# A change to a kernel

A Trainium2 kernel in raw Bass. Each change is traced through the code before it is run; then its result is given, and at the end why.

## The inputs

From the reference program:

~~~python
D_MODEL = 1024
BATCH = 1
SEQ = 256
DEPTH = 2
N_META = 16
GRID_W = 64
BLOCK = 128
FRONT_PAD = BLOCK - N_META
EPS = 1e-6
D_FF = 4 * D_MODEL
A_HEADS = 4
A_DK = 128
A_DV = 128
A_CHUNK = 64
A_CONV = 5
A_QKW = A_HEADS * A_DK
A_VW = A_HEADS * A_DV
B_HEADS = 8
B_KV = 2
B_HD = 64
B_WIN = 128
B_QW = B_HEADS * B_HD
B_KVW = B_KV * B_HD
C_HEADS = 8
C_KV = 2
C_HD = 128
C_QW = C_HEADS * C_HD
C_KVW = C_KV * C_HD
ROPE_THETA = 10000.0
MIX_AB = A_VW + B_QW
AB_SIZES = (A_QKW, A_QKW, A_VW, A_VW, 2 * A_HEADS, 2 * A_HEADS, B_QW, B_KVW, B_KVW)
IN_AB = sum(AB_SIZES)
IN_C = C_QW + 2 * C_KVW
N_MEM = 256
NEG_INF = -1e30
HEAD_DIM = 64
ROPE_DIM = HEAD_DIM // 4
ROPE_THETA_2 = 500000.0
A_HEADS_2 = 8
A_WIDTH = A_HEADS_2 * HEAD_DIM
MOBA_BLOCK = 256
MOBA_TOPK = 3
MOBA_QCHUNK = 32
B_GROUPS = 8
B_WIDTH = B_GROUPS * HEAD_DIM
GMLP_CHUNK = 128
GLA_HEADS = 4
GLA_DK = (D_MODEL // 2) // GLA_HEADS
GLA_DV = D_MODEL // GLA_HEADS
GLA_LOWRANK = 16
GLA_TAU = 16.0
GLA_CHUNK = 64
def setup_inputs(seed=0):
    out = dict(first_inputs(seed))
    for name, value in second_inputs(seed + 1).items():
        if name != "x":
            out[name + "_2"] = value
    return out
def setup_inputs(seed=0):
    import zlib
    import numpy as np
    out = dict(_drawn_inputs(seed))
    spreads = {}
    factors = {'attn_norm_g': 3.498,
     'a_out_norm_g': 5.881,
     'b_q_norm_g': 8.0,
     'b_k_norm_g': 8.0,
     'b_sink': 8.0,
     'c_q_norm_g': 8.0,
     'c_k_norm_g': 8.0,
     'norm_mix_2': 3.08,
     'norm_mem_q_2': 8.0,
     'norm_mem_kv_2': 8.0,
     'norm_ffn_2': 3.991,
     'ev_q_gain_2': 8.0,
     'ev_k_gain_2': 8.0,
     'ev_b_s_2': 8.0,
     'ev_ln_g_2': 8.0,
     'ev_ln_b_2': 8.0,
     'od_b_g_2': 8.0,
     'od_o_gain_2': 7.978,
     'xa_q_gain_2': 8.0,
     'xa_k_gain_2': 8.0}
    for name, (base, spread) in spreads.items():
        noise = np.random.default_rng([zlib.crc32(name.encode()), seed]).standard_normal(out[name].shape)
        drawn = base * np.exp(spread * noise) if base else spread * noise
        out[name] = jnp.asarray(drawn.astype(out[name].dtype))
    for name, factor in factors.items():
        out[name] = (out[name] * factor).astype(out[name].dtype)
    return out
~~~

## The kernel

This version passes the check below. Parts that the changes do not touch are left out, as marked.

~~~python
from contextlib import ExitStack
import numpy as np
import concourse.bass as bass
from concourse import mybir
F32, F32R, I32 = mybir.dt.float32, mybir.dt.float32r, mybir.dt.int32
ALU, ACT, AX = mybir.AluOpType, mybir.ActivationFunctionType, mybir.AxisListType
P = 128
D = 1024
KD = D // P
NMETA, SEQ, GRID_W = 16, 256, 64
T = NMETA + SEQ
REAL = slice(NMETA, T)
TILES = [(0, NMETA), (NMETA, NMETA + P), (NMETA + P, T)]
WINDOW = 128
BLOCK = 512
HALF = BLOCK // 2
# ... lines 17 to 25 left out
TILE = 64
# ... lines 27 to 69 left out
    for level in range(LEVELS):
# ... lines 71 to 86 left out
class Phase:
    def __init__(self, first, blocks, up=None, down=None, token_blocks=(), done=None):
        self.first, self.blocks, self.n, self.up, self.down = first, blocks, len(blocks), up, down
        self.token_blocks, self.done = token_blocks, done
def weight_plan(w):
    phases, at = {}, 0
    def cols(x, c, width=BLOCK, rows=slice(None), into=0):
        return (into, width, x[rows, c:c + width].rearrange("(k p) n -> p k n", p=P))
    def add(name, blocks, **more):
        nonlocal at
        phases[name] = Phase(at, blocks, **more)
        at += len(blocks)
    x = w["w_in_ab"][0]
# ... lines 100 to 106 stand in the diff
        blocks = [[(0, BLOCK, up[0])]]
        for i in range(N_UNITS):
            if i + 1 < N_UNITS:
                blocks.append([(0, BLOCK, up[i + 1])])
            blocks.append([(None, 0, down[i])])
        add(f"mlp{layer}", blocks, up=up, down=down)
    relu_mlp(0)
    x = w["w_qkv_c"][0]
    add("c_kv", [[cols(x, 1024)]], done=(1, 2, 4, 4))
    add("c_q", [[cols(x, c)] for c in (0, BLOCK)])
    add("c_out", [[cols(w["w_out_c"][0], c)] for c in (0, BLOCK)])
    relu_mlp(1)
    def second(layer):
# ... lines 120 to 128 left out
        gu, down = w["ffn_w_gu_2"][layer], w["ffn_w_down_2"][layer]
# ... lines 130 to 149 left out
def program(nc, w, out):
    phases, n_blocks = weight_plan(w)
    (_, C), (_, E) = shape_constants()
    (cw, ew) = (sum(n for _, n in C.values()), sum(n for _, n in E.values()))
    with ExitStack() as ctx:
        def sb(name, shape, dtype=F32):
            return ctx.enter_context(nc.sbuf_tensor(name, shape, dtype))
        def sem(name):
            return ctx.enter_context(nc.semaphore(name))
        raw = sb("raw", [P, 2, KD, BLOCK])
        w_hi = sb("w_hi", [P, 4, KD * P], F32R)
        w_lo = sb("w_lo", [P, 4, KD * P], F32R)
        hidden = sb("hidden", [P, KD, T])
# ... lines 163 to 165 left out
        a_hi, a_lo = sb("a_hi", [P, KD, T], F32R), sb("a_lo", [P, KD, T], F32R)
# ... lines 167 to 178 left out
        tile_bank = [ctx.enter_context(nc.psum_tensor(f"ps{i}", [P, 512], F32)) for i in range(4)]
        score_banks = ctx.enter_context(nc.psum_tensor("ps45", [P, 2, 512], F32))
        b4, b5 = score_banks[:, 0], score_banks[:, 1]
        b6, b7 = (ctx.enter_context(nc.psum_tensor(f"ps{i}", [P, 512], F32)) for i in (6, 7))
# ... lines 183 to 221 left out
        CHAINS = ((2, 1), (1, 0), (1, 1), (2, 0))
        FIRST = ((0, 0), (0, 1))
# ... lines 224 to 258 left out
        gu, gv, gt = area(mx, 7168, 4, SEQ), area(mx, 8192, 2, BLOCK), area(mx, 9216, 2, BLOCK)
# ... lines 260 to 278 left out
        tile_summed, tile_read = sem("tile_summed"), sem("tile_read")
# ... lines 280 to 296 left out
        M = {n: sem(n) for n in (
            "ab_turned ab_turn_read conv_done d_blocks d_copied d_cum d_cum_read d_diff d_dm d_egr d_first d_gate_exp d_gates d_gk d_kdec "
            "d_kn d_kq d_n d_nn d_o1 d_o d_o_read d_qe d_rows d_s d_s_kept d_s_read d_tiles d_turned d_v d_vnew d_w d_w_copied d_wk "
            "d_wk_copied d_x d_x5 d_x6 d_xt d_y d_yt f_ready f_t f_w f_w_copied f_x f_xt f_y "
            "q_meta sink_meta d_sq d_qsum d_rs d_normed g_ln g_mixed g_n g_read g_sq g_stat gelu kv_dup l_att l_attc l_e1 l_exp l_gate l_ks "
            "l_q l_qc l_qx l_off l_offc l_low l_lowc l_w_high l_w_low l_o l_oc l_qk l_scan rope_angle rope_sin silu_done silu_r ws_read "
            "ws_turned ").split()}
        landed_at, tile_at, wide, quarter_done, so_far = [], [0], [], [], [0, 0]
# ... lines 305 to 312 left out
        LOOP_BLOCKS, LOOP_TILES, LOOP_LANDED, LOOP_UNITS = 4, 24, 32, 2
# ... lines 314 to 321 left out
        def quarter(part, b, q):
            return part[:, q].rearrange("p (k n) -> p k n", n=(2 if wide[b] else 1) * P)
# ... lines 324 to 337 left out
        def g_out(c):
            return gt[:, c].rearrange("p (g i) -> p g i", g=4)
# ... lines 340 to 347 left out
        WINDOW_UNITS, AB_BEFORE = 17, 2
# ... lines 349 to 356 stand in the diff
        TOP = 6
        def prepared(chain):
# ... lines 359 to 364 stand in the diff
            s, e = TILES[chain[0]]
            return s, e, e - s
# ... lines 367 to 377 stand in the diff
            at_ = 0
            for c, (s, e) in enumerate(TILES):
                for d in range(2):
                    if (c, d) == chain:
                        return at_, 4 * (e - s)
                    at_ += 4 * (e - s)
        def inverse(chain):
            at_, n = chain_place(chain)
            return inner[:, 2176 + at_:2176 + at_ + n]
        def inner_product(chain):
            at_, n = chain_place(chain)
# ... lines 389 to 394 left out
        def off_blocks(d, b):
            low, high = slice(0, b), slice(b, 2 * b)
            for at_ in range(0, P, 2 * b):
                rows, cols = (low, high) if d == 0 else (high, low)
# ... lines 399 to 415 left out
        def first_of(name):
            return phases[name].first
# ... lines 418 to 465 left out
        def _(pe):
            op = [0]
            def split_ready(b, q, g=None):
                pe.wait_ge(low_split, looped(4 * b + q + 1, 4 * LOOP_BLOCKS, g))
# ... lines 470 to 495 left out
            def tile_t(b, t, x, ts, ready=None, g=None):
                split_ready(b, t, g)
                bank_free(b, t, g)
                transposed_tile(t, x, ts, tile_bank[t], ready).then_inc(tile_summed, 1)
            def block_wide(b, first, chunks, ts, ready, g=None):
                n = ts.stop - ts.start
                for t in range(8):
                    if t % 2 == 0:
                        split_ready(b, t // 2, g)
                    bank_free(b, t, g)
                    cols = slice(t % 2 * P, (t % 2 + 1) * P)
                    hi, lo = quarter(w_hi, b, t // 2), quarter(w_lo, b, t // 2)
                    for k in range(chunks):
                        if t == 0:
                            pe.wait_ge(operand_split, looped(ready + k + 1, 4 * LOOP_UNITS, g))
                        at_k = (first + k) % KD
                        pe.matmul(tile_bank[t % 4][:, 0:n], hi[:, k, cols], a[0][:, at_k, ts], start=k == 0, stop=False)
                        pe.matmul(tile_bank[t % 4][:, 0:n], hi[:, k, cols], a[1][:, at_k, ts], start=False, stop=False)
                        mm = pe.matmul(tile_bank[t % 4][:, 0:n], lo[:, k, cols], a[0][:, at_k, ts], start=False,
                                       stop=k == chunks - 1)
                    mm.then_inc(tile_summed, 1)
# ... lines 517 to 519 left out
            def tile_v(b, t, x, offset):
# ... lines 521 to 523 left out
                at_ = offset + t % 2 * P
                token_tile(t // 2 * 2, 2, P, x, slice(at_, at_ + P), tile_bank[t], 0).then_inc(tile_summed, 1)
# ... lines 526 to 558 left out
            def head_norms(units, swap=None, between=None):
                base, r0 = hn[0], ropes[0]
# ... lines 561 to 579 left out
            def attention(units, following, between=None):
# ... lines 581 to 634 left out
                if following is not None:
                    pe.wait_ge(tile_read, tile_at[first_of(following)])
# ... lines 637 to 679 left out
            def out_product(name, ts, ready):
                for i in range(phases[name].n):
                    block_t(phases[name].first + i, a, ts, ready=ready if i == 0 else None)
# ... lines 683 to 696 left out
            def mlp_swiglu(name, layer, ts):
# ... lines 698 to 707 left out
                block_wide(b, start // P, LAST_ROWS[layer] // P, ts, base + start // P)
                op[0] += D_FF2 // P
            def chunks_ready(n=KD):
                op[0] += n
                return [op[0] - n + k + 1 for k in range(n)]
            def delta_rows(chain):
                c, d = chain
                s, e, n = tokens_of(chain)
                for h, hs in enumerate(heads_of(n)):
# ... lines 717 to 722 stand in the diff
            def delta_queries(chain):
                s, e, n = tokens_of(chain)
                pe.wait_ge(M["d_diff"], prepared(chain))
                pe.wait_ge(M["d_egr"], prepared(chain))
                for h, hs in enumerate(heads_of(n)):
                    mm = pe.matmul(query_bank(chain)[0:n, hs], qkv[:, 4 + h, s:e], qkv[:, h, s:e], start=True, stop=True)
                mm.then_inc(M["d_kq"], 1)
            def delta_first(chain):
                c, d = chain
                s, e, n = tokens_of(chain)
# ... lines 733 to 737 left out
                for h, hs in enumerate(heads_of(n)):
                    mm = pe.matmul(query_bank(chain)[0:n, hs], qkv[:, 4 + h, s:e], qkv[:, h, s:e], start=True, stop=True)
                mm.then_inc(M["f_ready"], 1)
            def first_turn():
                for d in range(2):
                    pe.wait_ge(M["f_x"], d + 1)
                    for hs in heads_of(NMETA):
                        mm = pe.transpose(first_bank(d, 3)[0:NMETA, hs], inverse((0, d))[0:NMETA, hs], ident[0:NMETA, 0:NMETA])
                    mm.then_inc(M["f_t"], 1)
            def first_w(level):
                for d in range(2):
                    pe.wait_ge(M["f_xt"], 2 * (level - 1) + d + 1)
                    pe.wait_ge(M["f_x"], 2 * (level - 1) + d + 1)
                    for hs in heads_of(NMETA):
                        mm = pe.matmul(first_bank(d, 3)[0:NMETA, hs], nn[0, d][0:NMETA, hs], xt[0, d][0:NMETA, hs],
                                       start=True, stop=True)
                    mm.then_inc(M["f_w"], 1)
            def first_x(level):
                for d in range(2):
                    x = inverse((0, d))
                    pe.wait_ge(M["f_w_copied"], 2 * (level - 1) + d + 1)
                    if level < 3:
                        for hs in heads_of(NMETA):
                            pe.matmul(first_bank(d, 4)[0:NMETA, hs], x[0:NMETA, hs], wt[0, d][0:NMETA, hs],
                                      start=True, stop=True)
                    for hs in heads_of(NMETA):
                        mm = pe.matmul(first_bank(d, 5)[0:NMETA, hs], wt[0, d][0:NMETA, hs], x[0:NMETA, hs],
                                       start=True, stop=True)
                    mm.then_inc(M["f_y"], 1)
            def chain_w(level, chain):
# ... lines 768 to 774 stand in the diff
                    if level < TOP:
                        for block in tiles():
                            mm = pe.matmul(bank[block, h * TILE:(h + 1) * TILE], nn[chain][block, columns(h, block)],
                                           xt_tiles[chain][block, h], start=True, stop=True)
                    else:
                        (rows, cols), = off_blocks(chain[1], TILE)
                        mm = pe.matmul(bank[cols, h * TILE:(h + 1) * TILE], nn[chain][rows, columns(h, cols)],
                                       xt_tiles[chain][rows, h], start=True, stop=True)
                mm.then_inc(M["d_w"], 1)
# ... lines 784 to 789 stand in the diff
                if level < TOP - 1:
# ... lines 791 to 819 left out
            def key_product(chain):
                n = tokens_of(chain)[2]
                pe.wait_ge(M["d_kn"], KEY_NORMS.index(chain) + 1)
# ... lines 823 to 826 left out
            def state_product(chain, old):
                n = tokens_of(chain)[2]
                pe.wait_ge(M["d_wk_copied"], KEY_NORMS.index(chain) + 1)
# ... lines 830 to 833 left out
            def state_update(chain):
                n = tokens_of(chain)[2]
                pe.wait_ge(M["d_kdec"], KEY_DECAYS.index(chain) + 1)
                pe.wait_ge(M["d_vnew"], VALUES.index(chain) + 1)
# ... lines 838 to 841 left out
            def inner_output(chain, start, stop):
                n = tokens_of(chain)[2]
                pe.wait_ge(M["d_vnew"], VALUES.index(chain) + 1)
# ... lines 845 to 848 left out
            def state_output(chain, old):
# ... lines 850 to 877 stand in the diff
                    for chain in CHAINS:
# ... lines 879 to 1011 left out
            full = slice(0, T)
# ... lines 1013 to 1022 left out
            def kvb_tile(t):
                split_ready(b, t if t < 2 else 3)
                bank_free(b, t)
                transposed_tile(t, u, full, tile_bank[t]).then_inc(tile_summed, 1 if t < 2 else 2)
# ... lines 1027 to 1037 left out
            for m, h in window_units():
                lo, hi = TILES[m]
# ... lines 1040 to 1048 left out
            def window_step(k):
# ... lines 1050 to 1058 left out
                if j in (0, 1):
                    if j == 0:
                        pe.wait_ge(tile_read, tile_at[first_of("ab_out")])
# ... lines 1062 to 1071 left out
            def delta_turn(i, m, source):
# ... lines 1073 to 1076 left out
                for h in range(A_HEADS):
                    mm = pe.transpose(tile_bank[i % 4][0:e - s, h * P:(h + 1) * P], qkv[:, source + h, s:e], ident)
                mm.then_inc(M["d_turned"], 1)
            def delta_decays():
                pe.wait_ge(M["d_gates"], 1)
                for c, (s, e) in enumerate(TILES):
                    n = e - s
                    for d in range(2):
                        mm = pe.matmul(b6[0:n, 8 * c + 4 * d:8 * c + 4 * d + 4], table(("tri_f", "tri_b")[d])[0:n, 0:n],
                                       decay[0:n, c, 4 * d:4 * d + 4], start=True, stop=True)
                mm.then_inc(M["d_cum"], 1)
            attention(units, None, between=window_step)
# ... lines 1089 to 1095 stand in the diff
                for k in range(lo, hi):
                    turn_rows((b4, b5), [(m * P, P, mem_rows[:, m, k * P:k * P + P]) for m in range(2)])
            def query_swap(n):
                pe.wait_ge(tile_read, tile_at[first_of("c_q")] + n + 1)
                if n >= 2:
                    pe.wait_ge(query_turned, n - 1)
                pe.matmul((b6, b7)[n % 2][:, 0:SEQ], turn_gain, qc[:, n], start=True, stop=True).then_inc(query_swapped, 1)
            def head_sum(n):
                query_sum((b5, tile_bank[0])[n // 4], [(2 * (n % 4) + m, [head_sq[:, n % 2, m * P:m * P + P]]) for m in range(2)])
            def key_swap(i):
# ... lines 1106 to 1108 left out
                pe.matmul(b4[:, 0:T], table("swap_pairs"), hn_n[:, i, 0:T], start=True, stop=True).then_inc(hn_swapped, 1)
            def query_step(n):
# ... lines 1111 to 1120 left out
                if n == 7:
                    pe.wait_ge(tile_read, tile_at[first_of("c_q") + 1] + 1)
# ... lines 1123 to 1125 left out
            for t in range(2):
                split_ready(b, t)
                bank_free(b, t)
                transposed_tile(t, u, full, tile_bank[t], ready if t == 0 else None).then_inc(tile_summed, 1)
# ... lines 1130 to 1137 left out
            token_tile(2, 2, P, u, slice(144, 144 + P), tile_bank[2], HALF).then_inc(tile_summed, 1)
            memory_turns(4, 6)
            bank_free(b, 3)
            token_tile(2, 2, P, u, slice(0, P), tile_bank[3], 0).then_inc(tile_summed, 1)
# ... lines 1142 to 1176 left out
            for layer in range(2):
# ... lines 1178 to 1180 left out
                if layer == 0:
# ... lines 1182 to 1186 left out
                    def query_swap(n):
# ... lines 1188 to 1190 left out
                        pe.matmul((b6, b7)[n % 2][:, 0:SEQ], turn_gain, mq[:, n], start=True, stop=True).then_inc(query_swapped, 1)
# ... lines 1192 to 1246 left out
                if layer == 0:
                    pe.wait_ge(hn_ln, hn[0])
                    pe.wait_ge(tile_read, tile_at[first_of("xkv0")])
# ... lines 1250 to 1300 left out
                def last_sums(k):
                    if k == 1:
                        pe.wait_ge(tile_read, tile_at[first_of(f"x_out{layer}")])
# ... lines 1304 to 1312 left out
        def _(act):
# ... lines 1314 to 1319 left out
            def split_high(b, q, g=None):
                if b >= n_blocks:
                    return
                if q == 0:
                    act.wait_ge(raw_in[b % 2], looped(landed_at[b], LOOP_LANDED, g))
                if b >= 1:
                    act.wait_ge(tile_summed, looped(quarter_done[b - 1][q], LOOP_TILES, g))
                act.activation(quarter(w_hi, b, q), raw_quarter(b, q), ACT.Copy).then_inc(high_split, 1)
# ... lines 1328 to 1465 left out
            def pair_result(v):
                m, j = EV_PAIRS[v]
                act.wait_ge(pair_summed, v + 1)
                act.activation(product[0][:, j, 16 + m * P:16 + (m + 1) * P], b7[:, 0:P], ACT.Copy).then_inc(operand_high, 1)
                op[0] += 1
            def residual(name, norm, ts):
                def evac(i, t):
                    finish_chunk(4 * i + t, norm, (tile_read, tile_at[phases[name].first + i] + t + 1), ts)
                stream(name, evac)
            ff = [0]
            def mlp_relu(name, norm, ts):
# ... lines 1477 to 1482 left out
                def down(b, g=None):
                    for q in range(4):
                        split_high(b + 1, q, g)
# ... lines 1486 to 1497 left out
            def closing_down(b, norm, ts):
                for k in range(KD):
                    if norm is not None:
                        finish_chunk(k, norm, (tile_read, tile_at[b] + k + 1), ts)
                    if k % 2 == 1:
                        split_high(b + 1, k // 2)
# ... lines 1504 to 1533 left out
            def first_square(k):
# ... lines 1535 to 1539 left out
                act.activation(squares[:, f % 2], hidden[:, k], ACT.Square).then_inc(squared, 1)
# ... lines 1541 to 1611 left out
            def decays(chain):
                (c, d), n = chain, tokens_of(chain)[2]
                dh = slice(4 * d, 4 * d + 4)
                act.wait_ge(M["d_diff"], prepared(chain))
                act.activation(dm[chain][0:n, 0:4 * n], dm[chain][0:n, 0:4 * n], ACT.Exp).then_inc(M["d_dm"], 1)
                if chain in KEY_DECAYS:
                    ins = act.activation(kdf[0:n, c, dh], d_tmp[0:n, c, dh], ACT.Exp)
                if chain in KEY_DECAYS and chain in QUERY_DECAYS:
                    rows = row_bank(chain)[:, 0:4 * n].rearrange("p (h i) -> p h i", h=4)
                    act.activation(egl[:, c, dh], rows[:, :, last_token(chain)], ACT.Exp)
                if chain in QUERY_DECAYS:
                    ins = act.activation(decayed_queries(c, d), row_bank(chain)[:, 0:4 * n], ACT.Exp)
                ins.then_inc(M["d_egr"], 1)
            def first_copy(level):
                for d in range(2):
                    act.wait_ge(M["f_w"], 2 * (level - 1) + d + 1)
                    act.activation(wt[0, d][0:NMETA], first_bank(d, 3)[0:NMETA], ACT.Copy, scale=-1.0).then_inc(M["f_w_copied"], 1)
            def gather_blocks(chain):
                act.wait_ge(M["d_nn"], prepared(chain))
                for block in tiles():
# ... lines 1632 to 1650 stand in the diff
                    act.wait_ge(M["d_w"], chain_at(level, chain))
                    rows = slice(0, P) if level < TOP else half_of((chain[0], 1 - chain[1]))
                    ins = act.activation(wt[chain][rows, 0:HALF], bank[rows, 0:HALF], ACT.Copy, scale=-1.0)
                    ins.then_inc(M["d_w_copied"], 1)
                if level == TOP - 1:
                    for r, chain in enumerate(CHAINS):
                        act.wait_ge(M["d_y"], r + 1)
                        for rows, cols in off_blocks(chain[1], 32):
                            at_ = cols.start % TILE
                            ins = act.activation(inverse(chain)[rows].rearrange("p (h i) -> p h i", h=4)[:, :, cols],
# ... lines 1661 to 1667 stand in the diff
            act.wait_ge(M["d_o1"], 1)
            act.activation(o_delta[:, :, TILES[1][0]:TILES[1][1]], O_BANKS[1][:].rearrange("p (h i) -> p h i", h=4), ACT.Copy)\
# ... lines 1670 to 1673 left out
            def gated_norms(units, chunk_of, fill=None, first=None):
# ... lines 1675 to 1688 left out
                head_norms(units, between=between, first=first, used=lambda v, i: (hn_gated, g0 + (i - 1) * per))
                if fill is None:
# ... lines 1691 to 1697 stand in the diff
            def memory_square(k):
                f = fin[0]
# ... lines 1700 to 1703 left out
            for q in range(2):
                split_high(phases["c_q"].first, q)
# ... lines 1706 to 1735 left out
            for layer in range(2):
# ... lines 1737 to 1747 left out
                if layer == 0:
# ... lines 1749 to 1778 left out
                    def gate_norm(k):
                        if k == 2:
                            act.wait_ge(M["g_stat"], 1)
                            act.wait_ge(M["ws_turned"], 2)
                            act.activation(gt, gv, ACT.Square).then_inc(M["g_sq"], 1)
# ... lines 1784 to 1887 left out
        def _(dve):
# ... lines 1889 to 1894 left out
            def split_low(b, q, g=None):
                b, q = (b, q) if q >= 0 else (b - 1, 3)
                if b >= n_blocks:
                    return
                dve.wait_ge(high_split, looped(4 * b + q + 1, 4 * LOOP_BLOCKS, g))
                dve.tensor_tensor(quarter(w_lo, b, q), raw_quarter(b, q), quarter(w_hi, b, q).bitcast(F32), ALU.subtract)\
                    .then_inc(low_split, 1)
# ... lines 1902 to 1926 left out
            def scaled(target, t, gt, ts, scale=None):
                dve.wait_ge(tile_summed, gt + 1)
# ... lines 1929 to 1931 left out
            def scaled_tokens(target, t, gt, column):
                dve.wait_ge(tile_summed, gt + 1)
                dve.tensor_scalar(target, tile_bank[t][:, 0:HALF], column, None, ALU.mult).then_inc(tile_read, 1)
            def add_tile(k, t, gt, ts, first=False):
                dve.wait_ge(tile_summed, gt + 1)
                dve.wait_ge(tile_read, gt)
# ... lines 1938 to 1940 left out
            def head_norms(units, rope=None, gate=None, ts=slice(0, T), between=None):
                base, r0, n = hn[0], ropes[0], len(units)
                chunk = [0]
                def scale(i):
# ... lines 1945 to 1947 left out
                    if rope is not None and r0 + i >= 2:
                        dve.wait_ge(hn_swapped, r0 + i - 1)
# ... lines 1950 to 2084 left out
            def residual(name, norm, ts):
                def evac(i, t, gt):
                    add_tile(4 * i + t, t, gt, ts)
                    if 4 * i + t >= 1:
                        finish_low(4 * i + t - 1, norm, ts)
                    if 4 * i + t == KD - 1:
                        finish_low(KD - 1, norm, ts)
                stream(name, evac)
            ff = [0]
            def mlp_relu(name, norm, ts):
# ... lines 2095 to 2100 left out
                def up(b, unit, g=None):
                    for t in range(4):
                        gt, f = looped(tile_at[b] + t, LOOP_TILES, g), f0 + 4 * unit + t
# ... lines 2104 to 2109 left out
                        dve.wait_ge(tile_read, gt + 1)
# ... lines 2111 to 2127 left out
            def down(b, ts, norm=None, g=None):
                for k in range(KD):
                    add_tile(k, k % 4, looped(tile_at[b] + k, LOOP_TILES, g), ts)
                    if norm is not None and k >= 1:
                        finish_low(k - 1, norm, ts)
                    if norm is not None and k == KD - 1:
                        finish_low(k, norm, ts)
                    if k % 2 == 1:
                        split_low(b + 1, k // 2 - 1, g)
            ff_relu = 2 * D_FF // P
            def mlp_swiglu(name, norm, ts):
                b, n = phases[name].first, ts.stop - ts.start
                for i in range(D_FF2 // HALF):
                    for t in range(4):
                        gt = tile_at[b] + t
# ... lines 2143 to 2147 left out
                        if t >= 2:
                            ff[0] += 1
                            dve.wait_ge(operand_split, op[0])
                            dve.wait_ge(tile_read, gt + 1)
# ... lines 2152 to 2164 left out
            dve.tensor_copy(gains[:], b7[:, 0:96]).then_inc(turn_read, 1)
            def first_copy(k):
                dve.tensor_copy(hidden[:, k], chunk_bank(k)[:, 0:T]).then_inc(turn_read, 1)
# ... lines 2168 to 2188 left out
            full = slice(0, T)
# ... lines 2190 to 2205 left out
            def kvb_step(t):
                gt = tile_at[phases["ab_kvb"].first] + t
                if t < 2:
                    scaled((kb, hn_t[:, 0])[t], t, gt, full)
                else:
                    dve.wait_ge(tile_summed, gt + 1)
                    dve.tensor_tensor(hn_t[0:16, 1], tile_bank[2][0:16, 0:T], rs[0:16], ALU.mult).then_inc(tile_read, 2)
# ... lines 2213 to 2225 left out
            dve.tensor_copy(hab[:, 1:3], b7[:, 16:48].rearrange("p (m d) -> p m d", m=2)).then_inc(M["ab_turn_read"], 1)
# ... lines 2227 to 2234 left out
            def conv_step(k):
# ... lines 2236 to 2246 left out
                if k == 1:
                    dve.wait_ge(M["d_cum"], 1)
                    dve.tensor_copy(gcc[0:NMETA, 0], b6[0:NMETA, 0:8])
                    dve.tensor_copy(gcc[:, 1:3], b6[:, 8:24].rearrange("p (c h) -> p c h", c=2)).then_inc(M["d_cum_read"], 1)
# ... lines 2251 to 2266 left out
            def key_columns(chain):
                c, d = chain
                return tokens_of(chain)[2], c, slice(4 * d, 4 * d + 4)
            def differences(chain):
                n, c, dh = key_columns(chain)
                d = chain[1]
                if c:
                    dve.wait_ge(M["d_rows"], made(chain))
                else:
                    dve.wait_ge(M["f_ready"], d + 1)
                rows = row_bank(chain)[0:n, 0:4 * n]
                if chain in KEY_DECAYS:
                    dve.tensor_tensor(d_tmp[0:n, c, dh], by_head(rows)[:, :, last_token(chain)], gcc[0:n, c, dh], ALU.subtract)
                for h, hs in enumerate(heads_of(n)):
                    ins = dve.scalar_tensor_tensor(dm[chain][0:n, hs], rows[:, hs], gcc[0:n, c, 4 * d + h:4 * d + h + 1],
                                                   table(("neg_f", "neg_b")[d])[0:n, 0:n], ALU.subtract, ALU.add)
                ins.then_inc(M["d_diff"], 1)
            def key_products(chain):
                n, c, dh = key_columns(chain)
# ... lines 2286 to 2292 stand in the diff
                    ins = dve.scalar_tensor_tensor(nn[chain][0:n, hs], key_bank(chain)[0:n, hs],
                                                   beta[0:n, c, 4 * d + h:4 * d + h + 1], dm[chain][0:n, hs], ALU.mult, ALU.mult)
                ins.then_inc(M["d_nn"], 1)
            def query_products(chain):
                n = tokens_of(chain)[2]
                if chain[0]:
                    dve.wait_ge(M["d_kq"], made(chain))
                dve.tensor_tensor(inner_product(chain)[0:n], query_bank(chain)[0:n, 0:4 * n], dm[chain][0:n, 0:4 * n], ALU.mult)\
                    .then_inc(M["d_n"], 1)
            def level_mask(level, n):
                cols = min(n, TILE)
                return early_table(f"level{level}")[0:n, 0:cols].unsqueeze(1).to_broadcast([n, 4, cols])
            def first_identity(d):
                x, n = inverse((0, d))[0:NMETA], NMETA
                dve.wait_ge(M["d_nn"], prepared((0, d)))
                link(dve.tensor_tensor(by_head(x), by_head(nn[0, d][0:n]), level_mask(0, n), ALU.mult))
                dve.tensor_tensor(by_head(x), ident[0:n, 0:n].unsqueeze(1).to_broadcast([n, 4, n]), by_head(x), ALU.subtract)\
                    .then_inc(M["f_x"], 1)
            def first_turned():
                for d in range(2):
                    dve.wait_ge(M["f_t"], d + 1)
                    dve.tensor_copy(xt[0, d][0:NMETA], first_bank(d, 3)[0:NMETA]).then_inc(M["f_xt"], 1)
            def first_level(level):
                mask = level_mask(level, NMETA).bitcast(I32)
                for d in range(2):
                    dve.wait_ge(M["f_y"], 2 * (level - 1) + d + 1)
                    if level < 3:
                        dve.wait_ge(M["f_xt"], 2 * (level - 1) + d + 1)
                        dve.copy_predicated(by_head(xt[0, d][0:NMETA]), mask, by_head(first_bank(d, 4)[0:NMETA]))\
                            .then_inc(M["f_xt"], 1)
                    dve.wait_ge(M["f_x"], 2 * (level - 1) + d + 1)
                    dve.copy_predicated(by_head(inverse((0, d))[0:NMETA]), mask, by_head(first_bank(d, 5)[0:NMETA]))\
                        .then_inc(M["f_x"], 1)
            def turn_identity(chain):
                r = CHAINS.index(chain)
                dve.wait_ge(M["d_tiles"], r + 1)
                dve.wait_ge(M["d_blocks"], r + 1)
# ... lines 2330 to 2362 stand in the diff
                    if level < TOP:
                        dve.wait_ge(M["d_yt"], chain_at(level, chain))
                        dve.wait_ge(M["d_xt"], chain_at(level, chain))
                    if level < TOP - 1:
# ... lines 2367 to 2369 left out
                        if level < TOP - 2:
                            ins = dve.transpose(xt[chain][:, 0:HALF], xt[chain][:, HALF:BLOCK])
# ... lines 2372 to 2375 left out
                    elif level == TOP - 1:
                        rows, cols = list(off_blocks(chain[1], 32))[chain[1]]
                        at_ = slice(rows.start % TILE, rows.start % TILE + 32)
                        dve.tensor_copy(xt_tiles[chain][cols, :, at_], by_head(x_bank[cols, 0:HALF])[:, :, at_])\
                            .then_inc(M["d_xt"], 1)
                    else:
                        (rows, cols), = off_blocks(chain[1], 64)
                        dve.wait_ge(M["d_y"], 4 + r + 1)
                        dve.tensor_copy(by_head(x[rows])[:, :, cols], by_head(x_bank[rows, 0:HALF])).then_inc(M["d_x6"], 1)
            def new_values(chain):
                n, c, dh = key_columns(chain)
                dve.wait_ge(M["d_v"], VALUES.index(chain) + 1)
                dve.tensor_tensor(by_head(v_new[chain][0:n]), by_head(V_BANKS[chain][0:n]),
                                  beta[0:n, c, dh].unsqueeze(2).to_broadcast([n, 4, P]), ALU.mult).then_inc(M["d_vnew"], 1)
# ... lines 2390 to 2397 stand in the diff
                dve.wait_ge(M["d_s"], 3 + d)
# ... lines 2399 to 2405 left out
                dve.tensor_copy(o_delta[:, :, s:e], by_head(O_BANKS[c][:, 0:4 * (e - s)])).then_inc(M["d_o_read"], 1)
# ... lines 2407 to 2413 stand in the diff
                for i in range(4):
                    dve.wait_ge(turned, first_turn + i + 1)
                    dve.tensor_copy(out_rows[:, i // 2, i % 2 * BLOCK:(i % 2 + 1) * BLOCK],
                                    tile_bank[(first_turn + i) % 4][:]).then_inc(turn_read, 1)
            def memory_chunks(lo, hi):
                for k in range(lo, hi):
                    dve.wait_ge(turned, 11 + k)
                    dve.tensor_copy(memory[:, k], (b4, b5)[(10 + k) % 2][:, 0:SEQ]).then_inc(turn_read, 1)
# ... lines 2422 to 2433 left out
            dve.wait_ge(tile_summed, tile_at[kv] + 3)
# ... lines 2435 to 2437 left out
            dve.wait_ge(tile_summed, tile_at[kv] + 4)
            dve.tensor_scalar(vc[:, 0], tile_bank[3][:, 0:HALF], rs_tok[:, 0:1], None, ALU.mult).then_inc(tile_read, 1)
# ... lines 2440 to 2489 left out
            for layer in range(2):
# ... lines 2491 to 2497 left out
                def project_memory(i, t, gt):
                    if i < 2:
                        scaled(xk[:, 4 * i + t], t, gt, slice(0, SEQ), rs_mem)
                    else:
                        at_ = (i - 2) * BLOCK + t // 2 * HALF
# ... lines 2503 to 2632 left out
                else:
                    def project_od(i, t, gt):
                        if i == 1 and t == 0:
                            turn_rs(rs_tok[:, 0:2], 2)
                        if i in (2, 3):
                            at_ = (i - 2) * BLOCK + t // 2 * HALF
# ... lines 2639 to 2742 left out
        def _(pool):
# ... lines 2744 to 2790 left out
            def decay_queries(chain):
                s, e, n = tokens_of(chain)
                q = by_head(decayed_queries(*chain))
                pool.wait_ge(M["d_egr"], prepared(chain))
                pool.tensor_tensor(q, q, qkv[:, 0:4, s:e], ALU.mult).then_inc(M["d_qe"], 1)
            def weigh_keys(target, chain, weights, done):
                (c, d), n = chain, tokens_of(chain)[2]
                pool.wait_ge(M["d_egr"], prepared(chain))
# ... lines 2799 to 2858 left out
~~~

## The check

Each version is built for the chip and then run in the instruction-level simulator with its race detector on. The run must end, and the outputs must be finite and agree with the reference within bounds. A version can fail by a data race, a semaphore race, a deadlock, NaN or inf, wrong values, a read of memory that it has not written, or a refusal by the build. The simulator fills memory that was never written with NaN and refuses most reads of bytes that still belong to an earlier tile. The race detector takes semaphore waits and drains, with what follows from them, as order. Queue order serves between TensorE's matmuls and transposes, except in the row-tile case below; on another engine it does not order a compute instruction's write after an earlier compute instruction's read, whatever the distance. It also counts as data races, when nothing orders them, two engines on one PSUM bank and 32-partition quadrant, reads included; two matmuls from different row tiles of one tiling mode into one bank and quadrant; and two Pool instructions in which different Q7 cores both read or both write the same 16 partitions, the cores being counted from each operand's start partition. A wait on an engine's compute instruction covers its earlier compute instructions. Most reads of SBUF or PSUM bytes last written under another tensor's name are refused, padding included.

## Change 1, to the kernel above

~~~diff
--- before.py
+++ after.py
@@ -100,7 +100,8 @@
     add("ab_qb", [[cols(x, 2064)]])
     add("ab_kvb", [[cols(x, 2576, 256), cols(x, 2048, 128, into=256)]])
     add("ab_qkvz", [[cols(x, c)] for c in range(0, 2048, BLOCK)])
-    add("ab_out", [[cols(w["w_out_ab"][0], c)] for c in (0, BLOCK)])
+    x = w["w_out_ab"][0]
+    add("ab_out", [[(None, 0, x[rows:rows + BLOCK].rearrange("(k p) n -> p k n", p=P))] for rows in (BLOCK, 0)])
     def relu_mlp(layer):
         up = w["w_ff1"][layer].rearrange("(k p) (g n) -> g p k n", p=P, n=UNIT)
         down = w["w_ff2"][layer].rearrange("(g k p) n -> g p k n", p=P, k=UNIT // P)
@@ -349,8 +350,9 @@
         CONV_DVE = (2, 5, 8, 11)
         conv_part = area(mx, 9952, 2, T)
         delta_sq, delta_r = area(work, 0, 4, T), area(work, 4 * T, 4, T)
-        PREPARED = FIRST + CHAINS
-        CHAIN_BANKS = dict(zip(CHAINS, ((tile_bank[0], tile_bank[1]), (tile_bank[2], tile_bank[3]), (b4, b5), (b6, b7))))
+        PREPARED = CHAINS[0:1] + FIRST + CHAINS[1:]
+        CHAIN_BANKS = dict(zip(CHAINS, ((tile_bank[0], tile_bank[1]), (tile_bank[2], tile_bank[3]), (b4, b6), (b5, b7))))
+        KEY_BANKS = {2: tile_bank[1], 1: tile_bank[3]}
         KEY_DECAYS, QUERY_DECAYS = ((0, 0), (2, 1), (1, 0), (1, 1)), ((0, 1), (1, 0), (1, 1), (2, 0))
         KEY_NORMS = ((1, 0), (1, 1), (2, 0), (0, 1))
         VALUES = ((0, 0), (2, 1), (1, 0), (1, 1), (2, 0), (0, 1))
@@ -359,6 +361,8 @@
             return PREPARED.index(chain) + 1
         def made(chain):
             return CHAINS.index(chain) + 1
+        def products_order(chain):
+            return FIRST.index(chain) + 1 if chain in FIRST else CHAINS.index(chain) + 3
         def chain_at(level, chain):
             return 4 * (level - 1) + CHAINS.index(chain) + 1
         def tokens_of(chain):
@@ -367,11 +371,12 @@
         def heads_of(n):
             return [slice(h * n, (h + 1) * n) for h in range(A_HEADS)]
         def first_bank(d, what):
-            return (b6, b7)[d][:, 64 * what:64 * what + 64]
+            at_ = 64 * (3 * d + what % 3)
+            return b7[:, at_:at_ + 64]
         def row_bank(chain):
             return first_bank(chain[1], 0) if chain[0] == 0 else CHAIN_BANKS[chain][0][:]
         def key_bank(chain):
-            return first_bank(chain[1], 1) if chain[0] == 0 else CHAIN_BANKS[chain][1][:]
+            return first_bank(chain[1], 1) if chain[0] == 0 else KEY_BANKS[chain[0]][:]
         def query_bank(chain):
             return first_bank(chain[1], 2) if chain[0] == 0 else CHAIN_BANKS[chain][0][:]
         def chain_place(chain):
@@ -717,6 +722,8 @@
                     g = decay[0:n, c, 4 * d + h:4 * d + h + 1].to_broadcast([n, P])
                     mm = pe.matmul(row_bank(chain)[:, hs], g, table(("tri_f", "tri_b")[d])[0:n, 0:n], start=True, stop=True)
                 mm.then_inc(M["d_rows"], 1)
+            def delta_keys(chain):
+                s, e, n = tokens_of(chain)
                 for h, hs in enumerate(heads_of(n)):
                     mm = pe.matmul(key_bank(chain)[0:n, hs], qkv[:, 4 + h, s:e], qkv[:, 4 + h, s:e], start=True, stop=True)
                 mm.then_inc(M["d_gk"], 1)
@@ -768,7 +775,7 @@
                 bank = CHAIN_BANKS[chain][0]
                 pe.wait_ge(M["d_xt"], chain_at(level, chain))
                 if level == 1:
-                    pe.wait_ge(M["d_n"], prepared(chain))
+                    pe.wait_ge(M["d_n"], products_order(chain))
                 if level == TOP:
                     pe.wait_ge(M["d_x5"], CHAINS.index(chain) + 1)
                 for h in range(A_HEADS):
@@ -784,6 +791,12 @@
             def chain_x(level, chain):
                 w_bank, x_bank = CHAIN_BANKS[chain]
                 x, w = inverse(chain), wt[chain]
+                if level == 1:
+                    pe.wait_ge(M["d_nn"], len(PREPARED))
+                    if chain == CHAINS[2]:
+                        pe.wait_ge(tile_read, tile_at[first_of("ab_out")] + 8)
+                    if chain == CHAINS[3]:
+                        pe.wait_ge(M["f_x"], 8)
                 pe.wait_ge(M["d_w_copied"], chain_at(level, chain))
                 if level < TOP:
                     pe.wait_ge(M["d_x"], chain_at(level, chain))
@@ -850,28 +863,49 @@
                 pe.wait_ge(M["d_qe"], QUERY_DECAYS.index(chain) + 1)
                 for h, hs in enumerate(heads_of(tokens_of(chain)[2])):
                     pe.matmul(O_BANKS[chain[0]][:, hs], old(h), decayed_queries(*chain)[:, hs], start=False, stop=False)
+            def window_part(t):
+                b = first_of("ab_out")
+                if t % 2 == 0:
+                    split_ready(b, t // 2)
+                pe.wait_ge(tile_read, tile_at[b] + t)
+                cols = slice(t % 2 * P, (t % 2 + 1) * P)
+                hi, lo = quarter(w_hi, b, t // 2), quarter(w_lo, b, t // 2)
+                for k in range(4):
+                    pe.matmul(b6[:, 0:T], hi[:, k, cols], a_hi[:, 4 + k], start=k == 0, stop=False)
+                    pe.matmul(b6[:, 0:T], hi[:, k, cols], a_lo[:, 4 + k], start=False, stop=False)
+                    mm = pe.matmul(b6[:, 0:T], lo[:, k, cols], a_hi[:, 4 + k], start=False, stop=k == 3)
+                mm.then_inc(tile_summed, 1)
             def gated_delta():
                 pe.wait_ge(M["d_copied"], 6)
+                r0, r1, r2, r3 = CHAINS
+                delta_rows(r0)
+                delta_keys(r0)
                 pe.wait_ge(operand_split, window_ready)
-                r0, r1, r2, r3 = CHAINS
                 for chain in FIRST:
                     delta_first(chain)
-                delta_rows(r0)
                 delta_rows(r1)
+                delta_keys(r1)
+                delta_rows(r2)
+                delta_rows(r3)
+                window_part(0)
+                delta_queries(r0)
+                window_part(1)
                 first_turn()
-                delta_queries(r0)
+                window_part(2)
+                delta_queries(r1)
                 first_w(1)
-                delta_rows(r2)
+                window_part(3)
                 first_x(1)
-                delta_queries(r1)
+                delta_queries(r2)
+                window_part(4)
                 first_w(2)
+                window_part(5)
                 first_x(2)
-                delta_queries(r2)
+                delta_queries(r3)
+                window_part(6)
                 first_w(3)
+                window_part(7)
                 first_x(3)
-                pe.wait_ge(M["f_x"], 8)
-                delta_rows(r3)
-                delta_queries(r3)
                 for level in range(1, TOP + 1):
                     for chain in CHAINS:
                         chain_w(level, chain)
@@ -1089,7 +1123,8 @@
             window_ready = op[0]
             gated_delta()
             head_norms([(1, T, ones)] * 4)
-            out_product("ab_out", full, chunks_ready(4) + [window_ready] * 4)
+            op[0] += 4
+            block_wide(first_of("ab_out") + 1, 0, 4, full, op[0] - 4)
             mlp_relu("mlp0", full)
             ready = chunks_ready()
             def memory_turns(lo, hi):
@@ -1632,19 +1667,20 @@
                     ins = act.activation(xt_tiles[chain][block], nn[chain][block].rearrange("p (h i) -> p h i", h=4)[:, :, block],
                                          ACT.Copy, scale=-1.0)
                 ins.then_inc(M["d_blocks"], 1)
+            r0, r1, r2, r3 = CHAINS
+            decays(r0)
             for chain in FIRST:
                 decays(chain)
-            decays(CHAINS[0])
-            gather_blocks(CHAINS[0])
-            decays(CHAINS[1])
-            gather_blocks(CHAINS[1])
+            decays(r1)
+            gather_blocks(r0)
+            decays(r2)
+            gather_blocks(r1)
             first_copy(1)
-            decays(CHAINS[2])
+            decays(r3)
+            gather_blocks(r2)
             first_copy(2)
-            gather_blocks(CHAINS[2])
+            gather_blocks(r3)
             first_copy(3)
-            decays(CHAINS[3])
-            gather_blocks(CHAINS[3])
             for level in range(1, TOP + 1):
                 for chain in CHAINS:
                     bank = CHAIN_BANKS[chain][0]
@@ -1661,7 +1697,12 @@
                                                  CHAIN_BANKS[chain][0][rows, 0:HALF].rearrange("p (h i) -> p h i", h=4)
                                                  [:, :, at_:at_ + 32], ACT.Copy)
                         ins.then_inc(M["d_x5"], 1)
+            out_block = phases["ab_out"].first
+            for q in range(3):
+                split_high(out_block + 1, q)
             for i, chain in enumerate(KEY_NORMS):
+                if i == 2:
+                    split_high(out_block + 1, 3)
                 n = 4 * tokens_of(chain)[2]
                 act.wait_ge(M["d_wk"], i + 1)
                 act.activation(wk[chain][:, 0:n], WK_BANKS[chain][:, 0:n], ACT.Copy, scale=-1.0).then_inc(M["d_wk_copied"], 1)
@@ -1691,7 +1732,7 @@
                     high(len(units) - 1)
             gated, gts = [0], slice(0, T)
             gated_norms([(o_delta[:, h], T, 1.0 / P, T, (M["d_o_read"], 3)) for h in range(4)], range(4))
-            residual("ab_out", "mlp0", slice(0, T))
+            closing_down(out_block + 1, "mlp0", slice(0, T))
             norm_rs(rs, T)
             mlp_relu("mlp0", "attn1", slice(0, T))
             norm_rs(rs, T)
@@ -2286,7 +2327,7 @@
                 d = chain[1]
                 dve.wait_ge(M["d_dm"], prepared(chain))
                 if c:
-                    dve.wait_ge(M["d_gk"], made(chain))
+                    dve.wait_ge(M["d_gk"], 1 if chain[0] == 2 else 2)
                 else:
                     dve.wait_ge(M["d_egr"], prepared(chain))
                 for h, hs in enumerate(heads_of(n)):
@@ -2330,33 +2371,48 @@
                 dve.copy_predicated(x_tiles[chain], level_mask(0, P).bitcast(I32), xt_tiles[chain]).then_inc(M["d_x"], 1)
                 dve.wait_ge(M["d_x"], r + 1)
                 dve.transpose(xt[chain][:, HALF:BLOCK], xt[chain][:, 0:HALF]).then_inc(M["d_xt"], 1)
+            out_block = phases["ab_out"].first
+            def add_part(k):
+                gt = tile_at[out_block] + k
+                dve.wait_ge(tile_summed, gt + 1)
+                dve.wait_ge(tile_read, gt)
+                dve.tensor_tensor(hidden[:, k], b6[:, 0:T], hidden[:, k], ALU.add).then_inc(tile_read, 1)
             r0, r1, r2, r3 = CHAINS
+            differences(r0)
             for chain in FIRST:
                 differences(chain)
+            differences(r1)
+            add_part(0)
+            key_products(r0)
             for chain in FIRST:
                 key_products(chain)
                 query_products(chain)
                 first_identity(chain[1])
-            differences(r0)
-            key_products(r0)
+            add_part(1)
+            differences(r2)
+            split_low(out_block, 3)
+            query_products(r0)
+            turn_identity(r0)
             first_turned()
-            differences(r1)
-            query_products(r0)
+            add_part(2)
             key_products(r1)
+            differences(r3)
+            query_products(r1)
+            turn_identity(r1)
+            add_part(3)
             first_level(1)
-            turn_identity(r0)
-            differences(r2)
-            query_products(r1)
+            key_products(r2)
+            query_products(r2)
+            turn_identity(r2)
+            add_part(4)
+            key_products(r3)
+            add_part(5)
             first_level(2)
-            key_products(r2)
-            turn_identity(r1)
-            first_level(3)
-            differences(r3)
-            query_products(r2)
-            key_products(r3)
-            turn_identity(r2)
             query_products(r3)
             turn_identity(r3)
+            add_part(6)
+            add_part(7)
+            first_level(3)
             for level in range(1, TOP + 1):
                 for r, chain in enumerate(CHAINS):
                     x, x_bank = inverse(chain), CHAIN_BANKS[chain][1]
@@ -2390,8 +2446,10 @@
             new_values((0, 0))
             new_values((2, 1))
             for d in range(2):
+                split_low(out_block + 1, d)
                 dve.wait_ge(M["d_s"], d + 1)
                 dve.tensor_copy(state[:, d], by_head(S_BANKS[d][:])).then_inc(M["d_s_read"], 1)
+            split_low(out_block + 1, 2)
             new_values((1, 0))
             new_values((1, 1))
             for d in range(2):
@@ -2407,7 +2465,7 @@
             dve.wait_ge(M["silu_r"], 1)
             head_norms([([o_delta[:, h]], [col("a_out")], [o_delta[:, h]]) for h in range(4)],
                        gate=[za[:, h] for h in range(4)], ts=full)
-            residual("ab_out", "mlp0", full)
+            down(out_block + 1, full, "mlp0")
             rms_ready()
             mlp_relu("mlp0", "attn1", full)
             def closing(first_turn):
~~~

### Trace

1. The hunks, in order.
- `ab_out` becomes two row blocks, rows 512.. first and rows 0.. second, read with wide quarters.
- `PREPARED` puts r0=(2,1) ahead of the two FIRST chains. `CHAIN_BANKS` gives r2 (b4,b6) and r3 (b5,b7). `KEY_BANKS` is new (chunk 2: tile_bank[1], chunk 1: tile_bank[3]).
- `products_order` is added for `d_n`.
- `first_bank` moves both directions into b7, at columns 64*(3d + what%3). `key_bank` uses `KEY_BANKS`.
- `delta_rows` is split into rows and `delta_keys` (`d_rows`, `d_gk`). The level 1 wait of `chain_w` changes, and `chain_x` gains waits on `d_nn`, `tile_read` and `f_x`.
- `window_part` is added on b6, and the TensorE order in `gated_delta` is new.
- The output product becomes `block_wide`. ScalarE and VectorE get new orders, `add_part`, extra splits, `closing_down` and `down`.

2. `PREPARED`: r0=1, (0,0)=2, (0,1)=3, r1=4, r2=5, r3=6. VectorE issues differences r0, FIRST, r1, r2, r3, and ScalarE's decays use the same order. VectorE's key products run r0, FIRST, r1, r2, r3, so `d_nn` matches too. `d_n` is incremented by (0,0), (0,1), r0, r1, r2, r3, which matches `products_order` 1, 2, 3, 4, 5, 6. These counts close.

3. `d_gk`: only r0 and r1 call `delta_keys`. Chunk 2 waits for 1 and chunk 1 waits for 2. r2=(1,1) reads tile_bank[3], written by r1=(1,0), and r3=(2,0) reads tile_bank[1], written by r0. The product K K^T depends only on the chunk, so the shared values are right. `chain_x` at level 1 waits `d_nn` >= 6 before overwriting either bank, which closes that reuse.

4. Does the order deadlock? TensorE needs `d_diff` and `d_egr` >= 1 for `delta_queries(r0)`, and VectorE issues `differences(r0)` first. `add_part(1)` needs `window_part(1)`, which follows `delta_queries(r0)`; no later VectorE result is needed. `turn_identity(r0)` needs `gather_blocks(r0)`, which follows `decays(r1)` (`d_diff` 4, already issued). `first_level(1)` needs `first_copy(1)`, behind `gather_blocks(r1)` (`d_nn` 4), and `key_products(r1)` is earlier. `first_level(2)` needs `first_copy(2)`, behind `decays(r3)` (`d_diff` 6) and `gather_blocks(r2)` (`d_nn` 5), both earlier. `window_part(7)` follows `first_w(3)`, which needs only `f_xt` and `f_x` 6 from level 2. `first_x(3)` and `first_level(3)` come last. No cycle appears in the printed lines.

5. b6 in the window parts: `window_part(t)` waits `tile_read` >= tile_at+t, and `add_part(t)` waits `tile_summed` >= tile_at+t+1. The accesses alternate, and r2's `chain_x` waits for +8 before using b6. The `delta_decays` read of b6 (`d_cum_read`) precedes on VectorE, and gcc is read by `differences`; whether TensorE waits for it sits in omitted lines. The b6 sequence itself is ordered.

6. b7 columns: d=0 takes 0..191, d=1 takes 192..383. `what` 3, 4, 5 alias 0, 1, 2. For d=0, `first_turn` overwrites the row region after `f_x` 1. `f_x` follows `key_products`, which waits `d_dm` and `d_egr`, and `query_products`. The bytes are therefore safe within one direction.

7. Are the two directions, now in one bank, ordered against each other? The Trainium skill's PSUM page says that two different engines on one bank and quadrant collide even at disjoint columns, and that reads against reads count. Take `first_w(1)`. TensorE for d=0 writes `first_bank(0, 3)` (b7 columns 0..63, partitions 0..15) and does `then_inc(M["f_w"], 1)`. For d=1 it waits `f_xt` >= 2 and `f_x` >= 2, both VectorE increments from `first_turned` and `first_identity`, then writes b7 columns 192..255. ScalarE's `first_copy(1)` at d=0 waits `f_w` >= 1 and reads `first_bank(0, 3)` in b7, quadrant 0. The d=1 matmul does not wait for `f_w_copied`, and the d=0 copy does not wait for `f_w` 2. Both touch b7 quadrant 0 with nothing between them. All the lines of these two functions are printed.

8. Could ScalarE's place in its queue close it? Before `first_copy(1)` come `decays(r2)` (`d_diff` 5) and `gather_blocks(r1)` (`d_nn` 4). `key_products(r1)` on VectorE follows `add_part(2)`, which waits for `window_part(2)`. That part is issued after `first_turn` and before `first_w(1)`, so it does not cover the d=1 matmul. The level 1 pair stays open.

9. An earlier pair: `decays((0,1))` waits `d_diff` >= 3 and then reads `row_bank((0,1))`, b7 on all 128 partitions, because (0,1) is in `QUERY_DECAYS`. VectorE's `key_products((0,0))` waits `d_dm` >= 2 and `d_egr` >= 2, then reads `first_bank(0, 1)`, b7 columns 64..127 on partitions 0..15. `d_egr` 2 comes from `decays((0,0))`, so the later Exp for (0,1) is not covered. Nor does ScalarE wait for `d_nn`. Two engines read bank 7, quadrant 0, unordered.

10. `first_turn` has the same form. After `f_t` 1 the d=1 transposes need only `f_x` 2, while `first_turned` at d=0 waits `f_t` >= 1 and copies from b7. The TensorE write and the VectorE read are unordered. In `first_x(1)`, d=1 writes b7 after `f_w_copied` 2 while `first_level(1)` at d=0 waits only `f_y` 1 and reads b7. In the version before, d chose b6 or b7, so every such pair was on separate banks.

11. The split at the start: whether `delta_first((0,1))` waits for a reader of (0,0) is partly in omitted lines. The verdict does not need it.

12. The new `block_wide` call has 4 chunks and uses `op[0] - 4`, so the first wait is base+1 after the four gated units. `closing_down` reads 8 tiles, the same count as `down`. Nothing there fails before step 9.

13. Ranking: values, counts and progress look sound, and no deadlock was found. The b7 conflicts of steps 7, 9 and 10 are unordered under any reading of the waits, and they occur early in the run. The forecast is a data race in the form of a PSUM bank conflict on b7, first around the Exp for (0,1) against the VectorE reads for (0,0).

Verdict before the run: it fails with a data race (chance of passing: 4 in 100).

### Result

The version failed with a data race.

~~~text
PsumBankConflict: PSUM bank conflict (core 0): DVE READ(ps7) and the earlier PE WRITE(ps7) both use PSUM bank 7, partitions 0-31, and nothing orders them: the earlier instruction is PE instruction #781 and engine DVE is only synchronized with PE instructions through #777.
Prior Instruction I-1321 :  PE Matmult out=[dt.float32@ps7_set+240:[[512, 128], [1, 16]]] in=[dt.float32@cst_set+768:[[1963, 16], [1, 16]], dt.float32@small_set+95:[[768, 16], [0, 128]]] start_tensor_calc=True stop_tensor_calc=True tile_size=(32, 128) tile_position=(0, 0) 
Current Instruction I-15782 : DVE TensorTensor wait:S[f_ready]>=1 out=[dt.float32@small_set+208:[[768, 16], [1, 4]]] in=[dt.float32@ps7_set+15:[[512, 16], [16, 4]], dt.float32@small_set+112:[[768, 16], [1, 4]]] op=AluOpType.subtract 
~~~

## Trying a fix

Step 7 found this fault, and steps 9 and 10 name its siblings: the one-bank `first_bank`. In the message, DVE's subtract in `differences((0, 0))` has only `f_ready>=1` and PE #777, while PE #781 writes ps7 column 240, `row_bank((0, 1))`. Separate banks cure every pair; (0, 1) takes b5, so r3 must follow FIRST.

~~~diff
--- before.py
+++ after.py
@@ -372,6 +372,5 @@
             return [slice(h * n, (h + 1) * n) for h in range(A_HEADS)]
         def first_bank(d, what):
-            at_ = 64 * (3 * d + what % 3)
-            return b7[:, at_:at_ + 64]
+            return (b7, b5)[d][:, 64 * what:64 * what + 64]
         def row_bank(chain):
             return first_bank(chain[1], 0) if chain[0] == 0 else CHAIN_BANKS[chain][0][:]
@@ -887,5 +886,4 @@
                 delta_keys(r1)
                 delta_rows(r2)
-                delta_rows(r3)
                 window_part(0)
                 delta_queries(r0)
@@ -902,9 +900,11 @@
                 window_part(5)
                 first_x(2)
-                delta_queries(r3)
                 window_part(6)
                 first_w(3)
                 window_part(7)
                 first_x(3)
+                pe.wait_ge(M["f_x"], 8)
+                delta_rows(r3)
+                delta_queries(r3)
                 for level in range(1, TOP + 1):
                     for chain in CHAINS:
@@ -1677,9 +1677,9 @@
             gather_blocks(r1)
             first_copy(1)
-            decays(r3)
             gather_blocks(r2)
             first_copy(2)
+            first_copy(3)
+            decays(r3)
             gather_blocks(r3)
-            first_copy(3)
             for level in range(1, TOP + 1):
                 for chain in CHAINS:
@@ -2397,5 +2397,4 @@
             add_part(2)
             key_products(r1)
-            differences(r3)
             query_products(r1)
             turn_identity(r1)
@@ -2406,12 +2405,13 @@
             turn_identity(r2)
             add_part(4)
-            key_products(r3)
             add_part(5)
             first_level(2)
-            query_products(r3)
-            turn_identity(r3)
             add_part(6)
             add_part(7)
             first_level(3)
+            differences(r3)
+            key_products(r3)
+            query_products(r3)
+            turn_identity(r3)
             for level in range(1, TOP + 1):
                 for r, chain in enumerate(CHAINS):
~~~

With b7 for (0, 0) and b5 for (0, 1), each direction has its own bank, and `f_x` 8 frees b5 before `delta_rows(r3)`. All engines keep r3 last, so the counts of `PREPARED`, `d_rows`, `d_n` and `d_nn` hold and no cycle arises. Risks are an earlier reader of b5 in left-out attention lines, and left-out bank tables after the inversion that may not suit the new `CHAIN_BANKS`. A pass is likelier than not. Chance of passing: 66 in 100.

The patched version passed the check.

The pass shows that separate banks for the two directions remove the fault, and that b5 is free for (0, 1) and again for r3 after `f_x` 8. It does not show that separate banks are the only cure, since waits that order the two directions' accesses would also meet the rule. The patched version was not run on a chip. The patch cures the fault. It gives up the early rows, decays and products of r3, which now follow `first_x(3)` and `first_level(3)`. In the forecast, "All engines keep r3 last" guesses at Pool, whose order stands in left-out lines.

## Why change 1 failed

Two different engines on one PSUM bank and 32-partition quadrant need an order between them, whatever columns they use. The rule comes from the stated check, and the Trainium skill's PSUM page agrees: such accesses raise `PSUM_COLLISION` even at disjoint columns, and colliding reads mostly return wrong data. A chip would be harmed if the accesses overlap (not run).

Before the change, `(b6, b7)[d]` kept the directions in separate banks, so waits that count one direction at a time were enough.

The trace in hindsight. The forecast before the run was right. Steps 7, 9 and 10 decided it: one bank for two directions, with waits for one direction only. Step 13 is false in "first around the Exp for (0,1) against the VectorE reads for (0,0)": the message names an earlier pair, a `delta_first((0, 1))` matmul against the `differences((0, 0))` read. Step 11 left the start open because part of `delta_first` was left out. The printed query matmuls before the second `f_ready` increment already pointed to that pair, and the result settles the doubt. The run did not report the pairs of steps 7, 9 and 10; the patched version parts each of them by bank. Its pass does not test the order of step 4 as traced, because the work for r3 was moved.

To carry over. When two chains that had separate PSUM banks are packed into one, recheck every wait that counts only one chain, from the first producer on: disjoint columns do not separate two engines in one bank and quadrant.
